# Hybrid layer step: window attention, cross attention, SSD scan, output projection

A Trainium2 kernel in Tile, and a series of changes to it. Each change is traced through the code, then its result is given.

The kernel normalises the tokens into `hTh` and `hTl`, projects them with split high and low weights on the tensor engine, and runs window attention, cross attention, a convolution and a chunked state-space scan. The prompt results go to `cat_d`, and a two-stage output projection accumulates into the `yo` tiles before the final norm. Issue order is set in Python: `drive` interleaves a main generator with items from the `fill` queue, `ahead` runs the `prepare` of the next items, and `later` with `spend` resumes background generators such as `sample_ssm` when enough nominal time has passed. On-chip buffers are tagged slots in pools opened and closed as a stack on each side, left and right, and the waits between engines follow from the traced reads and writes of each tile.

## The inputs

The reference program's inputs, by name, type and shape:

~~~text
x_prompt: float32 [1, 1024, 1024]
x_sample: float32 [8, 1, 1024]
mem_prompt: float32 [1, 256, 1024]
cache_win_k: float32 [1, 8, 2048, 8, 64]
cache_win_v: float32 [1, 8, 2048, 8, 64]
cache_mem_k: float32 [1, 8, 256, 4, 128]
cache_mem_v: float32 [1, 8, 256, 4, 128]
state_conv: float32 [1, 8, 3, 2048]
state_ssm: float32 [1, 8, 16, 64, 128]
pos_sample: int32 [8, 1]
ln_g: float32 [1, 1024]
w_in: float32 [1, 1024, 6160]
conv_w: float32 [1, 4, 2048]
conv_b: float32 [1, 2048]
dt_bias: float32 [1, 16]
a_log: float32 [1, 16]
d_skip: float32 [1, 16]
ssd_norm_g: float32 [1, 1024]
mem_norm_g: float32 [1, 1024]
w_mem_kv: float32 [1, 1024, 1024]
w_out: float32 [1, 2048, 1024]
final_norm_g: float32 [1024]
~~~

## The kernel

This version passes the check below. Parts that the changes do not touch are left out, as marked.

~~~python
import math
from collections import deque
from contextlib import ExitStack
import numpy as np
import concourse.bass as bass
import concourse.tile as tile
from concourse import mybir
from concourse._compat import with_exitstack
F32 = mybir.dt.float32
F32R = mybir.dt.float32r
I32 = mybir.dt.int32
AF = mybir.ActivationFunctionType
ALU = mybir.AluOpType
AX = mybir.AxisListType
PSUM = bass.MemoryType.PSUM
DRAM = bass.MemoryType.DRAM
P = 128
D = 1024
S = 1024
NB = 8
NT = S // P
KT = D // P
TOK = S + NB
CH = TOK // 3
EPS = 1e-6
BIG = 1.0e30
HUGE = 3.0e38
C_Z, C_X, C_B, C_C, C_DT = 0, 1024, 2048, 2560, 3072
C_Q, C_K, C_V, C_GA, C_QC, C_GC = 3088, 3600, 4112, 4624, 5136, 5648
@with_exitstack
def hybrid_step(ctx: ExitStack, tc: tile.TileContext, i, o, dbg=None):
    nc = tc.nc
    PE, ACT, DVE, POOL, SP = nc.tensor, nc.scalar, nc.vector, nc.gpsimd, nc.sync
    const = ctx.enter_context(tc.tile_pool(name="const", bufs=1))
    dram = ctx.enter_context(tc.tile_pool(name="dram", bufs=1, space=DRAM))
    phase = {}
    def psum_phase(name, **bufs):
        if phase:
            phase["guard"].__exit__(None, None, None)
        phase["guard"] = tc.tile_pool(name="psum" + name, bufs=1, space=PSUM, reuse_waits="tile")
        phase["pool"], phase["bufs"] = phase["guard"].__enter__(), bufs
    def bank(tag, name):
        return phase["pool"].tile([P, 512], F32, tag=tag, name=name, bufs=phase["bufs"][tag])
    psum_phase("A", acc=4, tp=2, o=2)
    def load(name, shape, dt=F32, src=None, pool=const):
        t = pool.tile(shape, dt, tag=name, name=name)
        SP.dma_start(t, i[name] if src is None else src)
        return t
    def as32(ap):
        return ap.bitcast(F32)
    def split(h, l, src, hi=ACT, lo=POOL, mid=None):
        if hi is ACT:
            ACT.copy(h, src)
        else:
            hi.tensor_copy(h, src)
        lo.tensor_tensor(l, src, as32(h), op=ALU.subtract)
    ident = load("ident", [P, P])
    identr = const.tile([P, P], F32R, tag="identr", name="identr")
    ACT.copy(identr, ident)
    nhalf = const.tile([P, 1], F32, tag="nhalf", name="nhalf")
    POOL.memset(nhalf, -0.5)
    def rstd(out, ss, n, scale, eps):
        POOL.tensor_scalar(out, ss, scale, eps, op0=ALU.mult, op1=ALU.add)
        POOL.tensor_tensor(out, out, nhalf[:n], op=ALU.pow)
    guards = {}
    def open_pool(name, side="left"):
        guards[name] = tc.tile_pool(name=name, bufs=1, side=side, reuse_waits="tile")
        return guards[name].__enter__()
    def close_pool(*names):
        for name in names:
            guards.pop(name).__exit__(None, None, None)
# ... lines 72 to 74 left out
    def add(name, prepare, work, bar=False):
        fill.append([name, prepare, work, None, bar])
    def spend(ns):
        now[0] += ns
        for b in list(background):
            if now[0] >= b[0]:
                wait = next(b[1], None)
                if wait is None:
                    background.remove(b)
                else:
                    b[0] = now[0] + wait
    def ahead(most=2):
        for n, x in enumerate(list(fill)[:most]):
            if x[3] is None and not (n and fill[0][4] and fill[0][0] != "weights"):
                x[3] = (x[1](),)
    def step():
        while item or fill:
            if not item:
                ahead()
                x = fill.popleft()
                item.append((x[0], x[2](*x[3])))
            ns = next(item[0][1], None)
            if ns is not None:
                spend(ns)
                return ns
            finished.add(item.pop()[0])
        return 0
    def until(name):
        while name not in finished:
            if not step():
                assert name in finished, name
    def drain():
        while step():
            pass
    def drive(main, ratio):
        owed = 0.0
        for ns in main:
            owed += -ns if ns < 0 else ns * ratio
            if ns > 0:
                spend(ns)
            while owed > 0:
                ns = step()
                if not ns:
                    owed = 0.0
                owed -= ns
    def later(ns, work):
        background.append([now[0] + ns, work])
    def settle():
        while background:
            b = min(background)
            now[0] = max(now[0], b[0])
            spend(0)
    small = ctx.enter_context(tc.tile_pool(name="small", bufs=1))
    sm_ = lambda shape, tag: small.tile(shape, F32, tag=tag, name=tag)
# ... lines 129 to 131 left out
    cat_d = dram.tile([2, NT, P, 8, P], F32, tag="cat_d", name="cat_d")
    z_d = dram.tile([8, P, S], F32, tag="z_d", name="z_d")
    hp_ = open_pool("hpool", "right")
    hTh = hp_.tile([P, KT, TOK], F32R, tag="hTh", name="hTh")
    hTl = hp_.tile([P, KT, TOK], F32R, tag="hTl", name="hTl")
# ... lines 137 to 141 left out
    def wpiece(name, src, n, dst=None):
        raw = wp_.tile([P, 2, 512], F32, tag="raw", name="raw_" + name, bufs=3)
        for ap, off in src:
            SP.dma_start(raw[:, :, off:off + ap.shape[1]], ap.rearrange("(k p) n -> p k n", p=P))
        h = wp_.tile([P, 2, 512], F32R, tag="wh", name="wh_" + name, bufs=6)
        l = wp_.tile([P, 2, 512], F32R, tag="wl", name="wl_" + name, bufs=6)
        split(h[:, :, :n], l[:, :, :n], raw[:, :, :n], lo=DVE)
        return h, l
    def wslot(name, cols, w=None):
        w = i["w_in"] if w is None else w
        out = []
        for j in range(4):
            off, src = 0, []
            for c0, n in cols:
                src.append((w[256 * j:256 * j + 256, c0:c0 + n], off))
                off += n
            out.append(wpiece(f"{name}{j}", src, off))
        return out
    def tok_major(ps, slot, xh, xl, n=512):
        for kt in range(KT):
            wh, wl = (t[:, kt % 2, :n] for t in slot[kt // 2])
            a, b = xh(kt), xl(kt)
            PE.matmul(ps, lhsT=a, rhs=wh, start=(kt == 0), stop=False)
            PE.matmul(ps, lhsT=a, rhs=wl, start=False, stop=False)
            PE.matmul(ps, lhsT=b, rhs=wh, start=False, stop=(kt == KT - 1))
    low = [DVE]
    def fslot(name, c0, n=P, w=None):
        raw = w2_.tile([P, KT, P], F32, tag="fraw", name="raw_" + name, bufs=2)[:, :, :n]
        SP.dma_start(raw, (i["w_in"] if w is None else w)[:, c0:c0 + n].rearrange("(k p) n -> p k n", p=P))
        h = w2_.tile([P, KT, P], F32R, tag="fwh", name="wh_" + name, bufs=2)[:, :, :n]
        l = w2_.tile([P, KT, P], F32R, tag="fwl", name="wl_" + name, bufs=2)[:, :, :n]
        split(h, l, raw, lo=low[0])
        return h, l
    q_d = dram.tile([S, 512], F32, tag="q_d", name="q_d")
    def gain(name, pool):
        t = pool.tile([P, D], F32, tag="gain", name=name)
        SP.dma_start(t, i[name].unsqueeze(0).to_broadcast([P, D]))
        return t
    def norm_T(pool, name, src, n, g, dh, dl):
        x = pool.tile([P, D], F32, tag="x", name="x_" + name, bufs=2)[:n]
        SP.dma_start(x, src)
        xs = pool.tile([P, D], F32, tag="xs", name="xs_" + name, bufs=2)[:n]
        ss = pool.tile([P, 1], F32, tag="ss", name="ss_" + name, bufs=2)[:n]
        ACT.activation(xs, x, AF.Square, accum_out=ss)
        rs = pool.tile([P, 1], F32, tag="rs", name="rs_" + name, bufs=2)[:n]
# ... lines 187 to 196 left out
    def rope(out, x, n, c, s, eng):
        t = xp_.tile([P, 4, 8, 8], F32, tag="ropet", name="ropet")[:n]
        cb, sb = (v.unsqueeze(1).to_broadcast([n, 8, 8]) for v in (c, s))
        x1, x2 = x[:, :, 0:8], x[:, :, 8:16]
        eng.tensor_tensor(t[:, 0], x1, cb, op=ALU.mult)
        eng.tensor_tensor(t[:, 1], x2, sb, op=ALU.mult)
        eng.tensor_tensor(t[:, 2], x2, cb, op=ALU.mult)
        eng.tensor_tensor(t[:, 3], x1, sb, op=ALU.mult)
        eng.tensor_tensor(out[:, :, 0:8], t[:, 0], t[:, 1], op=ALU.subtract)
        eng.tensor_tensor(out[:, :, 8:16], t[:, 2], t[:, 3], op=ALU.add)
    pos = load("pos_sample", [NB, 1], I32, pool=xc_)
    inv = load("inv", [NB, 8], src=i["inv"].unsqueeze(0).to_broadcast([NB, 8]), pool=xc_)
    posf = xc_.tile([NB, 1], F32, tag="posf", name="posf")
    DVE.tensor_copy(posf, pos)
    ang = xc_.tile([NB, 8], F32, tag="ang", name="ang")
    DVE.tensor_scalar(ang, inv, posf, None, op0=ALU.mult)
    turn = xc_.tile([NB, 8], F32, tag="turn", name="turn")
    turni = xc_.tile([NB, 8], I32, tag="turni", name="turni")
# ... lines 215 to 217 left out
    red = xc_.tile([NB, 8], F32, tag="red", name="red")
# ... lines 219 to 223 left out
    for sign in (1.0, -1.0):
        over = xc_.tile([NB, 8], F32, tag=f"over{sign}", name="over")
# ... lines 226 to 228 left out
    sin_s = xc_.tile([NB, 8], F32, tag="sin_s", name="sin_s")
    cos_s = xc_.tile([NB, 8], F32, tag="cos_s", name="cos_s")
    halfpi = xc_.tile([NB, 1], F32, tag="halfpi", name="halfpi")
    POOL.memset(halfpi, math.pi / 2)
    ACT.activation(sin_s, red, AF.Sin)
    neg = xc_.tile([NB, 8], F32, tag="neg", name="neg")
# ... lines 235 to 237 left out
    def norm_chunk(T):
        cs = slice(T * P, T * P + P) if T < NT else slice(S, TOK)
        src = i["x_prompt"][cs] if T < NT else i["x_sample"]
        norm_T(xp_, f"{T}", src, cs.stop - cs.start, ln_g, hTh[:, :, cs], hTl[:, :, cs])
    norm_chunk(0)
    qs_d = dram.tile([NB, 512], F32, tag="qs_d", name="qs_d")
    for name, c0, out, row in (("q", C_Q, q_d, qs_d), ("k", C_K, o["win_k"], o["win_k_s"]), ("v", C_V, o["win_v"], o["win_v_s"])):
        slot = wslot(name, [(c0, 512)])
        for T in range(NT + 1):
# ... lines 247 to 252 left out
            t = xp_.tile([P, 512], F32, tag="qkv", name=f"{name}sb{T}", bufs=2)[:n]
# ... lines 254 to 270 left out
    selr = small.tile([32, 16], F32R, tag="selr", name="selr")
# ... lines 272 to 277 left out
    def memory_kv():
        mth = xp_.tile([P, KT, 256], F32R, tag="mth", name="mth")
        mtl = xp_.tile([P, KT, 256], F32R, tag="mtl", name="mtl")
# ... lines 281 to 284 left out
        for f in range(8):
# ... lines 286 to 292 left out
            t = xp_.tile([P, 256], F32, tag="mkv", name=f"mkv{f}", bufs=2)
            DVE.tensor_copy(t, ps)
            SP.dma_start(o["mem_k" if f < 4 else "mem_v"][:, f % 4], t)
    def feature_tile(name, c0, done, m=P):
        def work(wh, wl):
            for c in range(3):
                ps = bank("acc", f"{name}_{c}")[:m, :CH]
                cs = slice(c * CH, (c + 1) * CH)
                for kt in range(KT):
                    PE.matmul(ps, lhsT=wh[:, kt], rhs=hTh[:, kt, cs], start=(kt == 0), stop=False)
                    PE.matmul(ps, lhsT=wl[:, kt], rhs=hTh[:, kt, cs], start=False, stop=False)
                    PE.matmul(ps, lhsT=wh[:, kt], rhs=hTl[:, kt, cs], start=False, stop=(kt == KT - 1))
                    if kt == KT - 1:
                        done(ps, c, cs)
                    yield 437.0
        add(name, lambda: fslot(name, c0, m), lambda slot: work(*slot))
    def gate(acc, key, kt, gs, name):
        def done(ps, c, cs):
            t = gp_.tile([P, CH], F32, tag="gt", name=f"gt_{name}{c}", bufs=2)
            g = gp_.tile([P, CH], F32, tag="gg", name=f"gg_{name}{c}", bufs=3)
# ... lines 313 to 323 left out
    def z_tile(f):
        zs_ = []
        def done(ps, c, cs):
            if c == 0:
                zs_.append(gp_.tile([P, S], F32, tag="z", name=f"z{f}"))
            z = zs_[0]
            t = gp_.tile([P, CH], F32, tag="gt", name=f"tz{f}{c}", bufs=2)
            ACT.activation(t, ps, AF.Tanh, scale=0.5)
            n = min(cs.stop, S) - cs.start
            DVE.scalar_tensor_tensor(z[:, cs.start:cs.start + n], t[:, :n], 1.0, ps[:, :n], op0=ALU.add, op1=ALU.mult)
            if n < CH:
                DVE.scalar_tensor_tensor(zs[:, f], t[:, n:], 1.0, ps[:, n:], op0=ALU.add, op1=ALU.mult)
                SP.dma_start(z_d[f], z)
        feature_tile(f"z{f}", C_Z + P * f, done)
    def sample_attention(b_, name, H, sets, q_rows, rows_k, rows_v, scale, new, out):
        hd, R = 512 // H, NB * H
        t_ = lambda shape, tag, bufs=1: b_.tile(shape, F32, tag=tag, name=tag + name, bufs=bufs)
        wide = lambda tag, bufs: b_.tile([P, 512], F32, tag=tag, name=tag + name, bufs=bufs)
# ... lines 342 to 352 left out
        W = sets * P + (NB if new else 0)
# ... lines 354 to 399 left out
        def load_v(n):
            if n < len(order):
                g, s_, c = order[n]
                tiles[n] = wide("kt", 5)
                SP.dma_start(tiles[n], rows_v(4 * g + c, s_))
# ... lines 405 to 426 left out
    CS = 128 ** -0.5
# ... lines 428 to 430 left out
    def sample_cross(b_):
        qc_d = dram.tile([NB, 512], F32, tag="qc_d", name="qc_d")
        tp = bank("tp", "qcT")
        for c in range(4):
            PE.transpose(tp[:NB, c * P:(c + 1) * P], qcs[:, c], ident)
        qcr = b_.tile([NB, 512], F32, tag="qcr", name="qcr")
        DVE.tensor_copy(qcr, tp[:NB])
        SP.dma_start(qc_d, qcr)
        mem = lambda a: lambda b, s_: a[b, s_ * P:(s_ + 1) * P]
        yield from sample_attention(b_, "m", 4, 2, qc_d, mem(ck), mem(cv), CS, None, oXs)
    def samples():
        yield from sample_attention(sa_, "w", 8, 3, qs_d, win(wk), win(wv), 0.125, (o["win_k_s"], o["win_v_s"], 3.0), oAs)
        while "qc3" not in finished:
            yield 1000.0
        yield from sample_cross(sa_)
# ... lines 446 to 453 left out
    mkh = cp_.tile([P, 4, 256], F32R, tag="mkh", name="mkh")
    mkl = cp_.tile([P, 4, 256], F32R, tag="mkl", name="mkl")
    mvs = cp_.tile([P, 2, 4, P], F32, tag="mvs", name="mvs")
    q_c, cacc = {}, {}
    def q_tile(c):
        def done(ps, n, cs):
            if n == 0:
                q_c[c] = [cp_.tile([P, S], F32R, tag=t, name=f"{t}{c}", bufs=4) for t in ("qch", "qcl")]
            qh, ql = q_c[c]
            e = min(cs.stop, S) - cs.start
            split(qh[:, cs.start:cs.start + e], ql[:, cs.start:cs.start + e], ps[:, :e], lo=DVE)
            if e < CH:
                DVE.tensor_copy(qcs[:, c], ps[:, e:])
        feature_tile(f"qc{c}", C_QC + P * c, done)
    def cross_attention():
        units = [(c, b, t) for c in range(4) for b in range(2) for t in range(2)]
        ps, pts, N = {}, {}, len(units)
        for n in range(N + 3):
            if n < N:
# ... lines 473 to 476 left out
                mx = cp_.tile([P, 3, 2], F32, tag="cmx", name=f"cmx{n}", bufs=4)
                p = ps[n] = cp_.tile([P, 2, 256], F32, tag="cp", name=f"cp{n}", bufs=3)
                for k in range(2):
                    T = 4 * b + 2 * t + k
# ... lines 481 to 492 left out
            if 2 <= n < N + 2:
                c, b, t = units[n - 2]
                if t == 0:
                    pts[c, b] = cp_.tile([P, 2, 512], F32, tag="cpt", name=f"cpt{c}{b}", bufs=2)
# ... lines 497 to 503 left out
            if n >= 3 and units[n - 3][2] == 1:
# ... lines 505 to 509 left out
                if b == 0:
                    cacc[c] = ca_.tile([P, S], F32, tag="cacc", name=f"cacc{c}", bufs=4)
# ... lines 512 to 517 left out
    for f in range(8):
        t = cp_.tile([P, 256], F32, tag="mkr", name=f"mkr{f}", bufs=2)
# ... lines 520 to 541 left out
    ml_d = dram.tile([4, 96, P], F32, tag="ml_d", name="ml_d")
    w_d = dram.tile([4, 3, 2, S], F32, tag="w_d", name="w_d")
    aacc = {}
    kl, halves = [], [slice(64 * h, 64 * h + 64) for h in range(2)]
    for h in range(2):
        kl.append(ap_.tile([P, S], F32R, tag=f"kl{h}", name=f"kl{h}"))
        POOL.memset(as32(kl[h][halves[1 - h]]), 0.0)
    def window_attention(hp):
        hs = slice(hp * P, (hp + 1) * P)
        big = lambda tag, dt=F32, bufs=1: ap_.tile([P, S], dt, tag=tag, name=f"{tag}_{hp}", bufs=bufs)
# ... lines 552 to 554 left out
        for c in range(2):
            rows = slice(512 * c, 512 * c + 512)
            raws.append([ap_.tile([P, 4, 2, 64], F32, tag=t, name=f"{t}_{hp}{c}", bufs=2) for t in ("qt", "kt")])
            for t, src in zip(raws[c], (q_d[:, hs], win_k)):
                SP.dma_start(t, src[rows].rearrange("(c p) (h d) -> p c h d", p=P, h=2))
        for c in range(2):
            rows, (qt, kt) = slice(512 * c, 512 * c + 512), raws[c]
            qs4 = ap_.tile([P, 4, 4, 64], F32R, tag="qs4", name=f"qs4_{hp}{c}")
            ks4 = ap_.tile([P, 4, 2, 2, 64], F32R, tag="ks4", name=f"ks4_{hp}{c}")
            kls = ap_.tile([P, 4, 2, 64], F32R, tag="kls", name=f"kls_{hp}{c}")
# ... lines 565 to 582 left out
        v1, v2, v3 = (ap_.tile([P, 8, P], F32, tag=f"v{n}", name=f"v{n}_{hp}") for n in range(3))
# ... lines 584 to 587 left out
        ml = ap_.tile([P, 2, 2, 3, 8], F32, tag="ml", name=f"ml_{hp}")
# ... lines 589 to 601 left out
        for n in range(N + 4):
            if n < N:
# ... lines 604 to 610 left out
                for h in range(2):
                    sm = ap_.tile([P, 256], F32, tag="sm", name=f"sm_{hp}{n}{h}", bufs=3)[:, :w]
# ... lines 613 to 615 left out
                    p = ps[n, h] = ap_.tile([P, 256], F32, tag="p", name=f"p_{hp}{n}{h}", bufs=6)
                    ACT.activation(p[:, :w], sm, AF.Exp, scale=-1.0, bias=mx, accum_out=den)
                yield 430.0
            if 2 <= n < N + 2:
                k = len(units[n - 2][4])
                tp = bank("tp", f"pT_{hp}{n}").rearrange("p (h k) -> p h k", h=2)
                pt = pts[n - 2] = ap_.tile([P, 2, 256], F32, tag="pt", name=f"pt_{hp}{n}", bufs=3)
# ... lines 623 to 649 left out
        mlT = ap_.tile([96, P], F32, tag="mlT", name=f"mlT_{hp}", bufs=1)
        DVE.tensor_copy(mlT, tp[:96, :P])
        SP.dma_start(ml_d[hp], mlT)
        rb = ap_.tile([16, 2, 3, P], F32, tag="rb", name=f"rb_{hp}", bufs=1)
# ... lines 654 to 659 left out
        nat = ap_.tile([16, 2, 3, P], F32, tag="nat", name=f"nat_{hp}", bufs=1)
# ... lines 661 to 664 left out
        mm = ap_.tile([16, P], F32, tag="mm", name=f"mm_{hp}", bufs=1)
        wt = ap_.tile([16, 3, P], F32, tag="wt", name=f"wt_{hp}", bufs=1)
# ... lines 667 to 677 left out
        for r in range(3):
            wb = ap_.tile([P, S], F32, tag="wb", name=f"wb_{hp}{r}", bufs=2)
# ... lines 680 to 685 left out
    def projections(names):
        for name in names.split():
            n = int(name[-1])
            if name[0] == "z":
                z_tile(n)
            else:
                feature_tile(name, C_GA + P * n, gate(aacc, f"att{n}", n, gsA[:, n], f"a{n}"))
    for hp, names in enumerate(("z1 z2", "z3 ga0", "z4 ga1 z5", "ga2 z6 z7")):
        projections(names)
        drive(window_attention(hp), (1.2, 1.1, 1.0, 0.8)[hp])
    projections("ga3")
    drain()
    DVE.tensor_tensor(catAXs[:, :4], oAs, gsA, op=ALU.mult)
    DVE.tensor_tensor(catAXs[:, 4:], oXs, gsX, op=ALU.mult)
    close_pool("apool", "gp")
    psum_phase("C", acc=2, sc=2, tp=2, o=2)
    zp_ = open_pool("zpool")
    sc_ = open_pool("scpool")
    cvB_ = open_pool("convB")
    cv_ = open_pool("conv", "right")
    dp_ = open_pool("dpool")
    one = lambda shape, tag, dt=F32: sc_.tile(shape, dt, tag=tag, name=tag)
    tmp = lambda shape, tag, dt=F32: dp_.tile(shape, dt, tag=tag, name=tag)
    dtT = tmp([32, TOK], "dtT")
    dt, acs, dtd, cd = one([P, 9, 16], "dt"), *(one([P, 8, 16], n) for n in ("acs", "dtd", "cd"))
    rows = one([32, S], "rows", F32R)
    flat = lambda t: t.rearrange("p t h -> p (t h)")
    def dt_slot():
        raw = w2_.tile([P, KT, P], F32, tag="fraw", name="raw_dt", bufs=2)[:, :, :16]
        SP.dma_start(raw, i["w_in"][:, C_DT:C_DT + 16].rearrange("(k p) n -> p k n", p=P))
        w = w2_.tile([P, KT, P], F32R, tag="fwh", name="w_dt", bufs=2)[:, :, :32]
        split(w[:, :, :16], w[:, :, 16:], raw, lo=DVE)
        return w
    def dt_raw(w):
        for c in range(3):
            ps = bank("acc", f"dt_{c}")[:32, :CH]
            cs = slice(c * CH, (c + 1) * CH)
            for kt in range(KT):
                PE.matmul(ps, lhsT=w[:, kt], rhs=hTh[:, kt, cs], start=(kt == 0), stop=False)
                PE.matmul(ps, lhsT=w[:, kt], rhs=hTl[:, kt, cs], start=False, stop=(kt == KT - 1))
                yield 290.0
            ACT.copy(dtT[:, cs], ps)
        later(800.0, dt_work())
# ... lines 729 to 775 left out
    ss_d = dram.tile([4, S], F32, tag="ss_d", name="ss_d")
    rs_d = dram.tile([4, S], F32, tag="rs_d", name="rs_d")
    def conv_tile(ft, pool, key):
        state = []
        def done(ps, c, cs):
            if c == 0:
                state.append(cv_.tile([P, 3 + TOK], F32, tag="xb", name=f"xb{ft}", bufs=2))
                POOL.memset(state[0][:, 0:3], 0.0)
            xb = state[0]
            ACT.copy(xb[:, 3 + cs.start:3 + cs.stop], ps)
            if c < 2:
                return
            POOL.tensor_copy(cvp[:, ft], xb[:, S:S + 3])
            POOL.tensor_copy(xsr[:, ft], xb[:, 3 + S:])
            xc = xconv[key] = pool.tile([P, S], F32, tag=key[0], name=f"xc{ft}")
            ACT.activation(xc, xb[:, 3:3 + S], AF.Identity, scale=cw[:, ft, 3:4], bias=cb[:, ft:ft + 1])
            for k in range(3):
                DVE.scalar_tensor_tensor(xc, xb[:, k:k + S], cw[:, ft, k:k + 1], xc, op0=ALU.mult, op1=ALU.add)
            for b in range(2):
                half = slice(512 * b, 512 * b + 512)
                t = cv_.tile([P, 512], F32, tag="tanh", name=f"th{ft}{b}")
                ACT.activation(t, xc[:, half], AF.Tanh)
                DVE.scalar_tensor_tensor(xc[:, half], t, 1.0, xc[:, half], op0=ALU.add, op1=ALU.mult)
        feature_tile(f"conv{ft}", C_X + P * ft, done)
    xconv = {}
    def conv_group(g):
        pool = (cv_, cvB_)[g % 2]
        for key, ft in (("xB", 8 + g), ("x0", 2 * g), ("xC", 12 + g), ("x1", 2 * g + 1)):
            conv_tile(ft, pool, (key, g))
    def ssd_group(g):
        Bt, Ct = xconv["xB", g], xconv["xC", g]
        xt = [xconv["x0", g], xconv["x1", g]]
        zt = {}
        for f in (2 * g, 2 * g + 1):
            zt[f] = zp_.tile([P, S], F32, tag="zt", name=f"zt{f}", bufs=3)
            SP.dma_start(zt[f], z_d[f])
        hs = slice(4 * g, 4 * g + 4)
        bc64 = lambda t, n=4: t.unsqueeze(2).to_broadcast([P, n, 64])
        cols = lambda T: slice(T * P, (T + 1) * P)
        halves = [slice(512 * b, 512 * b + 512) for b in range(2)]
        xds, xes, bts, sts, cbms, ms, cxs, st = {}, {}, {}, {}, {}, {}, {}, None
        sts[0] = None
        for k in range(13):
            if k < 8:
                T, c = k, cols(k)
                tp = bank("tp", f"xT{g}{T}")
                for n, t in enumerate((xt[0], xt[1], Bt)):
                    PE.transpose(tp[:, cols(n)], t[:, c], ident)
                x4 = tp[:, :256].rearrange("p (h d) -> p h d", h=4)
                xds[T] = sp_.tile([P, 4, 64], F32, tag="xdt", name=f"xdt{g}{T}", bufs=8)
                DVE.tensor_tensor(xds[T], x4, bc64(dt[:, T, hs]), op=ALU.mult)
                xes[T] = sp_.tile([P, 4, 64], F32, tag="xdd", name=f"xdd{g}{T}", bufs=3)
                DVE.tensor_tensor(xes[T], x4, bc64(dtd[:, T, hs]), op=ALU.mult)
                bts[T] = sp_.tile([P, P], F32, tag="bt", name=f"bt{g}{T}", bufs=3)
                ACT.copy(bts[T], tp[:, 256:384])
                yield 327.0
            if k in (1, 5):
# ... lines 833 to 837 left out
                cbms[b] = sp_.tile([P, 4, P], F32, tag="cbm", name=f"cbm{g}{b}", bufs=2)
                DVE.tensor_tensor(cbms[b], cbp.rearrange("p (t l) -> p t l", t=4), tri.unsqueeze(1).to_broadcast([P, 4, P]), op=ALU.mult)
                yield 872.0
            if k >= 5:
# ... lines 842 to 847 left out
                for n in range(4):
                    T = 4 * b + n
# ... lines 850 to 853 left out
                if j == 1:
                    f = 2 * g + jp
                    yt = sp_.tile([P, 512], F32, tag="yt", name=f"yt{g}{u}")
# ... lines 857 to 859 left out
            if 2 <= k < 10:
# ... lines 861 to 864 left out
                m = ms[u] = sp_.tile([P, 4, P], F32, tag="m", name=f"m{g}{u}", bufs=4)
# ... lines 866 to 869 left out
                cx = cxs[u] = sp_.tile([P, 512], F32, tag="cx", name=f"cx{g}{u}", bufs=3)
# ... lines 871 to 873 left out
            if 2 <= k < 10:
                T = k - 2
                sn = bank("tp", f"sn{g}{T}")[:, :256]
                PE.matmul(sn, lhsT=bts.pop(T), rhs=xes.pop(T).rearrange("p h d -> p (h d)"), start=True, stop=True)
                new = sp_.tile([P, 4, 64], F32, tag="st", name=f"st{g}{T}", bufs=8)
# ... lines 879 to 881 left out
                else:
                    stc = sp_.tile([P, 4, 64], F32, tag="stc", name=f"stc{g}{T}")
# ... lines 884 to 890 left out
        so = sp_.tile([P, 256], F32, tag="so", name=f"so{g}", bufs=1)
# ... lines 892 to 894 left out
    def group_norm(g, zt):
        sqs = {}
        for b in range(2):
            for f in range(2):
                sqs[b, f] = zp_.tile([P, 512], F32, tag="sq", name=f"sq{g}{b}{f}", bufs=4)
# ... lines 900 to 908 left out
        sr = zp_.tile([P, 256], F32, tag="sr", name=f"sr{g}", bufs=1)
# ... lines 910 to 912 left out
        rs = zp_.tile([P, 8], F32, tag="rs", name=f"rs{g}", bufs=1)
        SP.dma_start(rs, ss_d[g].rearrange("(p n) -> p n", n=8))
        POOL.tensor_scalar(rs, rs, 1.0 / 256, 4 * EPS, op0=ALU.mult, op1=ALU.add)
        POOL.tensor_tensor(rs, rs, nhalf.to_broadcast([P, 8]), op=ALU.pow)
        SP.dma_start(rs_d[g].rearrange("(p n) -> p n", n=8), rs)
        for b in range(2):
            half = slice(512 * b, 512 * b + 512)
            rb = zp_.tile([P, 512], F32, tag="rsb", name=f"rsb{g}{b}", bufs=1)
            SP.dma_start(rb, rs_d[g, half].unsqueeze(0).to_broadcast([P, 512]))
            for f in (2 * g, 2 * g + 1):
                DVE.scalar_tensor_tensor(zt[f][:, half], zt[f][:, half], ng[:, f:f + 1], rb, op0=ALU.mult, op1=ALU.mult)
        for f in (2 * g, 2 * g + 1):
            SP.dma_start(cat_d[1, :, :, f].rearrange("t p n -> p t n"), zt[f].rearrange("p (t n) -> p t n", n=P))
    add("dt", dt_slot, dt_raw)
    conv_group(0)
    until("conv1")
    settle()
    close_pool("dpool")
    sp_ = open_pool("spool")
    for g in range(3):
        conv_group(g + 1)
        until(f"conv{9 + g}")
        drive(ssd_group(g), (1.5, 1.5, 2.6)[g])
    drain()
    SP.dma_start(o["conv"], cvp)
    close_pool("conv", "w2", "hpool")
    ow = open_pool("ow", "right")
    op1 = open_pool("op1", "right")
    N1 = 4
    yo = [op1.tile([P, D], F32, tag=f"yo{T}", name=f"yo{T}") for T in range(N1)]
    pieces = {}
    def out_piece(stage, half, q):
        r0 = 1024 * (1 - stage) + 256 * q
        raw = ow.tile([P, 2, 512], F32, tag="oraw", name=f"oraw{stage}{half}{q}", bufs=2)
        SP.dma_start(raw, i["w_out"][r0:r0 + 256, 512 * half:512 * half + 512].rearrange("(k p) n -> p k n", p=P))
        wh = ow.tile([P, 2, 512], F32R, tag="owh", name=f"owh{stage}{half}{q}", bufs=8)
        wl = ow.tile([P, 2, 512], F32R, tag="owl", name=f"owl{stage}{half}{q}", bufs=8)
        split(wh, wl, raw, lo=DVE)
        pieces[half, q] = wh, wl
    def out_chunk(stage, *Ts, fin=None):
        rows = lambda T: P if T < NT else NB
        def prepare():
            out = []
            for T in Ts:
                n = rows(T)
                big = "" if T < NT else "s"
                xh = ow.tile([P, 8, n], F32R, tag="oxh" + big, name=f"oxh{stage}{T}", bufs=2 if T < NT else 1)
                xl = ow.tile([P, 8, n], F32R, tag="oxl" + big, name=f"oxl{stage}{T}", bufs=2 if T < NT else 1)
                if T < NT:
                    ct = ow.tile([P, 8, P], F32, tag="oct", name=f"oct{stage}{T}", bufs=2)
                    SP.dma_start(ct, cat_d[stage, T])
                else:
                    ct = catSs if stage else catAXs
                split(xh, xl, ct, lo=DVE)
                out.append((xh, xl))
            return out
        def load_x(T):
            SP.dma_start(yo[T][:rows(T)], i["x_prompt"][T * P:T * P + P] if T < NT else i["x_sample"])
        def work(xs):
            if stage == 0:
                for T in Ts:
                    load_x(T)
            for half in range(2):
                ps = [bank("acc", f"op{stage}{T}{half}")[:rows(T)] for T in Ts]
                steps = [(kt, n) for kt in range(8) for n in range(len(Ts))]
                if half:
                    steps.sort(key=lambda x: x[1])
                for kt, n in steps:
                        T = Ts[n]
                        if half and n and kt == 0:
                            ahead(1 + (stage == 0 and T == NT))
                        wh, wl = (t[:, kt % 2] for t in pieces[half, kt // 2])
                        xh, xl = xs[n]
                        PE.matmul(ps[n], lhsT=xh[:, kt], rhs=wh, start=(kt == 0), stop=False)
                        PE.matmul(ps[n], lhsT=xh[:, kt], rhs=wl, start=False, stop=False)
                        PE.matmul(ps[n], lhsT=xl[:, kt], rhs=wh, start=False, stop=(kt == 7))
                        if kt == 7:
                            v = yo[T][:rows(T), 512 * half:512 * half + 512]
                            DVE.tensor_tensor(v, v, ps[n], op=ALU.add)
                        yield 640.0
            if stage == 1:
                for T in Ts:
                    n, y = rows(T), yo[T][:rows(T)]
                    ss = fin.tile([P, 2], F32, tag="oss", name=f"oss{T}", bufs=2)[:n]
                    for half in range(2):
                        sq = fin.tile([P, 512], F32, tag="osq", name=f"osq{T}{half}", bufs=2)[:n]
                        ACT.activation(sq, y[:, 512 * half:512 * half + 512], AF.Square, accum_out=ss[:, half:half + 1])
                    POOL.tensor_tensor(ss[:, 0:1], ss[:, 0:1], ss[:, 1:2], op=ALU.add)
                    rstd(ss[:, 0:1], ss[:, 0:1], n, 1.0 / D, EPS)
                    DVE.scalar_tensor_tensor(y, y, ss[:, 0:1], fg[:n], op0=ALU.mult, op1=ALU.mult)
                    SP.dma_start(o["y"][T * P:T * P + n] if T < NT else o["y_s"], y)
        add(f"out{stage}{Ts[-1]}", prepare, work, len(Ts) > 1)
    out_chunk(0, 0, 1)
    for T in range(2, N1):
        out_chunk(0, T)
    for q in range(4):
        out_piece(0, 0, q)
    ahead()
    for q in range(4):
        out_piece(0, 1, q)
    drive(ssd_group(3), 1.9)
    close_pool("spool", "convB", "scpool")
    def sample_ssm(b_):
        t_ = lambda shape, tag, bufs=1: b_.tile(shape, F32, tag=tag, name=tag, bufs=bufs)
        sv = load("state_conv", [P, 16, NB, 3], pool=b_)
        new = t_([P, 16, NB, 3], "svn")
        POOL.tensor_copy(new[:, :, :, 0:2], sv[:, :, :, 1:3])
        POOL.tensor_copy(new[:, :, :, 2], xsr)
        SP.dma_start(o["conv_s"], new)
        u, t = t_([P, 16, NB], "svu"), t_([P, 16, NB], "svt")
        bc = lambda ap: ap.to_broadcast([P, 16, NB])
        DVE.tensor_tensor(u, xsr, bc(cw[:, :, 3:4]), op=ALU.mult)
        DVE.tensor_tensor(u, u, bc(cb.unsqueeze(2)), op=ALU.add)
        for k in range(3):
            DVE.tensor_tensor(t, sv[:, :, :, k], bc(cw[:, :, k:k + 1]), op=ALU.mult)
# ... lines 1028 to 1030 left out
        xs_d = dram.tile([NB, 2048], F32, tag="xs_d", name="xs_d")
        dt_d = dram.tile([NB, 16], F32, tag="dt_d", name="dt_d")
        y_d = dram.tile([NB, 1024], F32, tag="y_d", name="y_d")
# ... lines 1034 to 1043 left out
        x, dtc, na, dk = t_([P, 64], "sx"), t_([P, 1], "sdt"), t_([P, 1], "sna"), t_([P, 1], "sdk")
        bt, ct = t_([P, P], "sB"), t_([P, P], "sC")
        for b in range(NB):
            r = slice(16 * b, 16 * b + 16)
            SP.dma_start(x[r], xs_d[b, 0:1024].rearrange("(h p) -> h p", h=16))
            SP.dma_start(bt[r], xs_d[b, 1024:1536].rearrange("(g n) -> g n", g=4).unsqueeze(1).to_broadcast([4, 4, P]))
            SP.dma_start(ct[r], xs_d[b, 1536:2048].rearrange("(g n) -> g n", g=4).unsqueeze(1).to_broadcast([4, 4, P]))
        SP.dma_start(dtc, dt_d.rearrange("b (h o) -> (b h) o", o=1))
        SP.dma_start(na, i["a_log"].rearrange("(h o) -> h o", o=1).unsqueeze(0).to_broadcast([NB, 16, 1]))
        SP.dma_start(dk, i["d_skip"].rearrange("(h o) -> h o", o=1).unsqueeze(0).to_broadcast([NB, 16, 1]))
        ACT.activation(na, na, AF.Exp)
        DVE.tensor_tensor(na, na, dtc, op=ALU.mult)
        ACT.activation(na, na, AF.Exp, scale=-1.0)
        xd, ys = t_([P, 64], "sxd"), t_([P, 64], "sys")
        DVE.tensor_scalar(xd, x, dtc, None, op0=ALU.mult)
        n8 = 8
        for q in range(64 // n8):
            r = slice(n8 * q, n8 * q + n8)
            wide = [P, n8, P]
            h, w = t_(wide, "sh", 2), t_(wide, "sw", 2)
            SP.dma_start(h, i["state_ssm"][:, r])
            POOL.tensor_tensor(w, xd[:, r].unsqueeze(2).to_broadcast(wide), bt.unsqueeze(1).to_broadcast(wide), op=ALU.mult)
            DVE.scalar_tensor_tensor(h, h, na, w, op0=ALU.mult, op1=ALU.add)
            SP.dma_start(o["ssm_s"][:, r], h)
            POOL.tensor_tensor(w, h, ct.unsqueeze(1).to_broadcast(wide), op=ALU.mult)
            DVE.tensor_reduce(ys[:, r], w, axis=AX.X, op=ALU.add)
        DVE.scalar_tensor_tensor(ys, x, dk, ys, op0=ALU.mult, op1=ALU.add)
        SP.dma_start(y_d.rearrange("b (h p) -> (b h) p", p=64), ys)
        yr = t_([NB, 1024], "yr")
        SP.dma_start(yr, y_d)
        yield 60000.0
        tp = bank("tp", "ysT")
        for k in range(8):
            PE.transpose(tp[:, NB * k:NB * k + NB], yr[:, k * P:(k + 1) * P], ident[:NB, :NB])
        yz, sq = t_([P, 8, NB], "yz"), t_([P, 8, NB], "ysq")
        DVE.tensor_tensor(yz, tp[:, :64].rearrange("p (f b) -> p f b", b=NB), zs, op=ALU.mult)
        DVE.tensor_tensor(sq, yz, yz, op=ALU.mult)
        yield 2000.0
        ps = bank("tp", "yss")
        PE.matmul(ps[:, :64], lhsT=ones, rhs=sq.rearrange("p f b -> p (f b)"), start=True, stop=True)
        rs, ss = t_([P, 4, NB], "yrs"), t_([P, 8, NB], "yss")
        DVE.tensor_copy(ss, ps[:, :64].rearrange("p (f b) -> p f b", b=NB))
        ssv = ss.rearrange("p (g f) b -> p g f b", f=2)
        DVE.tensor_tensor(rs, ssv[:, :, 0], ssv[:, :, 1], op=ALU.add)
        POOL.tensor_scalar(rs, rs, 1.0 / 256, 4 * EPS, op0=ALU.mult, op1=ALU.add)
        POOL.tensor_tensor(rs, rs, nhalf.unsqueeze(2).to_broadcast([P, 4, NB]), op=ALU.pow)
        yzv = yz.rearrange("p (g f) b -> p g f b", f=2)
        DVE.tensor_tensor(yzv, yzv, rs.unsqueeze(2).to_broadcast([P, 4, 2, NB]), op=ALU.mult)
# ... lines 1092 to 1094 left out
    yo += [op2.tile([P, D], F32, tag=f"yo{T}", name=f"yo{T}") for T in range(N1, NT + 1)]
    b_ = open_pool("bpool")
    later(0, sample_ssm(b_))
    for Ts in ((4,), (5,), (6,), (7, NT)):
        out_chunk(0, *Ts)
    def next_weights(_):
        for half in range(2):
            for q in range(4):
                out_piece(1, half, q)
        yield from ()
    add("weights", lambda: None, next_weights, True)
    for Ts in ((0, 1), (2,), (3,), (4,), (5,), (6,), (7,), (NT,)):
        out_chunk(1, *Ts, fin=op2)
    until("out16")
    settle()
    drain()
    close_pool("bpool", "op2", "zpool", "op1", "ow")
    phase["guard"].__exit__(None, None, None)
IN_SHAPES = ["x_prompt", "x_sample", "mem_prompt", "cache_win_k", "cache_win_v", "cache_mem_k", "cache_mem_v",
             "state_conv", "state_ssm", "pos_sample", "ln_g", "w_in", "conv_w", "conv_b", "dt_bias", "a_log",
             "d_skip", "ssd_norm_g", "mem_norm_g", "w_mem_kv", "w_out", "final_norm_g"]
OUTS = {
    "y": (S, D), "y_s": (NB, D), "win_k": (S, 512), "win_v": (S, 512), "mem_k": (P, 4, 256), "mem_v": (P, 4, 256),
    "conv": (P, 16, 3), "ssm": (1024, 128), "win_k_s": (NB, 512), "win_v_s": (NB, 512),
    "conv_s": (P, 16, NB, 3), "ssm_s": (P, 64, 128),
}
def feature_tiles(a):
    a = a.reshape(a.shape[:-1] + (a.shape[-1] // P, P))
    return np.ascontiguousarray(np.moveaxis(a, (-1, -2), (0, 1)))
def arrays_in(inp):
    a = {n: np.asarray(inp[n]) for n in IN_SHAPES}
    out = {
        "x_prompt": a["x_prompt"][0], "x_sample": a["x_sample"][:, 0], "mem_prompt": a["mem_prompt"][0],
        "cache_win_k": a["cache_win_k"].reshape(NB, 2048, 512), "cache_win_v": a["cache_win_v"].reshape(NB, 2048, 512),
        "cache_mem_k": a["cache_mem_k"].reshape(NB, 256, 512), "cache_mem_v": a["cache_mem_v"].reshape(NB, 256, 512),
        "state_conv": feature_tiles(a["state_conv"][0]), "state_ssm": a["state_ssm"].reshape(P, 64, 128),
        "pos_sample": a["pos_sample"], "ln_g": a["ln_g"][0], "w_in": a["w_in"][0],
        "conv_w": feature_tiles(a["conv_w"][0]), "conv_b": feature_tiles(a["conv_b"][0]),
        "dt_bias": a["dt_bias"][0], "a_log": a["a_log"][0], "d_skip": a["d_skip"][0],
        "ssd_norm_g": feature_tiles(a["ssd_norm_g"][0]), "mem_norm_g": a["mem_norm_g"][0],
        "w_mem_kv": a["w_mem_kv"][0], "w_out": a["w_out"][0], "final_norm_g": a["final_norm_g"],
    }
    inv = (500000.0 ** (-np.arange(8) / 8.0)).astype(np.float32)
    ang = (np.arange(S, dtype=np.float32)[:, None] * inv).astype(np.float64)
    lay = lambda t: np.ascontiguousarray(t.astype(np.float32).reshape(NT, P, 8).transpose(1, 0, 2))
    out["cos"], out["sin"], out["inv"] = lay(np.cos(ang)), lay(np.sin(ang)), inv
    out["ident"] = np.eye(P, dtype=np.float32)
    off = np.arange(P)[:, None] + P - np.arange(256)[None]
    out["mask1"] = np.where((off >= 0) & (off <= P), 0.0, -BIG).astype(np.float32)
    off = np.arange(P)[:, None] - np.arange(P)[None]
    out["mask3"] = np.where((off >= 0) & (off % 2 == 0), 0.0, -BIG).astype(np.float32)
    row = np.arange(P) % 32
    for H in (8, 4):
        out[f"hmask{H}"] = (row[:, None] == np.arange(512)[None] // (512 // H)).astype(np.float32)
    out["selb"] = (np.arange(P)[:, None] // 32 == np.arange(4)[None]).astype(np.float32)
    out["eyen"] = np.where(np.eye(NB) > 0, 0.0, -BIG).astype(np.float32)
    out["tri"] = np.triu(np.ones((P, P), np.float32))
    out["sel"] = np.tile(np.eye(16, dtype=np.float32), (2, 1))
    return {n: np.ascontiguousarray(v) for n, v in out.items()}
def kernel(**inputs):
    import concourse.bacc as bacc
    from concourse.bass_utils import run_bass_kernel_spmd
    nc = bacc.Bacc("TRN2", target_bir_lowering=False, num_devices=1)
    arrays = arrays_in(inputs)
    i = {n: nc.dram_tensor(n, a.shape, mybir.dt.from_np(a.dtype), kind="ExternalInput").ap() for n, a in arrays.items()}
    o = {n: nc.dram_tensor("o_" + n, s, F32, kind="ExternalOutput").ap() for n, s in OUTS.items()}
    with tile.TileContext(nc) as tc:
        hybrid_step(tc, i, o)
    r = run_bass_kernel_spmd(nc, [arrays], core_ids=[0]).results[0]
    r = {n: np.asarray(r["o_" + n]) for n in OUTS}
    conv = r["conv"].transpose(2, 1, 0).reshape(1, 1, 3, 2048)
    conv_s = r["conv_s"].transpose(2, 3, 1, 0).reshape(1, NB, 3, 2048)
    mem = lambda a: np.ascontiguousarray(a.transpose(2, 1, 0)).reshape(1, 1, 256, 4, 128)
    return (
        r["y"].reshape(1, S, D), r["y_s"].reshape(NB, 1, D),
        r["win_k"].reshape(1, 1, S, 8, 64), r["win_v"].reshape(1, 1, S, 8, 64),
        mem(r["mem_k"]), mem(r["mem_v"]),
        np.ascontiguousarray(conv), r["ssm"].reshape(1, 1, 16, 64, 128),
        r["win_k_s"].reshape(1, NB, 1, 8, 64), r["win_v_s"].reshape(1, NB, 1, 8, 64),
        np.ascontiguousarray(conv_s), r["ssm_s"].reshape(1, NB, 16, 64, 128),
    )
~~~

## The check

Each version is built for the chip and then run in the instruction-level simulator with its race detector on. The run must end, and the outputs must be finite and agree with the reference within bounds. A version can fail by a data race (a PSUM bank conflict among them), a semaphore race, a deadlock, NaN or inf, wrong values, a read of memory that it has not written, or a refusal by the build. The simulator fills memory that was never written with NaN and refuses most reads of bytes that still belong to an earlier tile. Tile gives a tile its slot at its first write; tiles of one tag take their slots in the order in which the code first writes them, while other ready work may be reordered; a deadlock over slots is found when the kernel is built.

## Change 1, to the kernel above

~~~diff
--- before.py
+++ after.py
@@ -1057,21 +1057,26 @@
         xd, ys = t_([P, 64], "sxd"), t_([P, 64], "sys")
         DVE.tensor_scalar(xd, x, dtc, None, op0=ALU.mult)
         n8 = 8
-        for q in range(64 // n8):
-            r = slice(n8 * q, n8 * q + n8)
-            wide = [P, n8, P]
-            h, w = t_(wide, "sh", 2), t_(wide, "sw", 2)
-            SP.dma_start(h, i["state_ssm"][:, r])
-            POOL.tensor_tensor(w, xd[:, r].unsqueeze(2).to_broadcast(wide), bt.unsqueeze(1).to_broadcast(wide), op=ALU.mult)
-            DVE.scalar_tensor_tensor(h, h, na, w, op0=ALU.mult, op1=ALU.add)
-            SP.dma_start(o["ssm_s"][:, r], h)
-            POOL.tensor_tensor(w, h, ct.unsqueeze(1).to_broadcast(wide), op=ALU.mult)
-            DVE.tensor_reduce(ys[:, r], w, axis=AX.X, op=ALU.add)
+        wide, hw, nq = [P, n8, P], {}, 64 // n8
+        for k in range(nq + 2):
+            if k < nq:
+                hw[k] = h, w = t_(wide, "sh", 2), t_(wide, "sw", 3)
+                r = slice(n8 * k, n8 * k + n8)
+                SP.dma_start(h, i["state_ssm"][:, r])
+                POOL.tensor_tensor(w, xd[:, r].unsqueeze(2).to_broadcast(wide), bt.unsqueeze(1).to_broadcast(wide), op=ALU.mult)
+            if 1 <= k <= nq:
+                h, w = hw[k - 1]
+                DVE.scalar_tensor_tensor(h, h, na, w, op0=ALU.mult, op1=ALU.add)
+                SP.dma_start(o["ssm_s"][:, n8 * (k - 1):n8 * k], h)
+                POOL.tensor_tensor(w, h, ct.unsqueeze(1).to_broadcast(wide), op=ALU.mult)
+            if k >= 2:
+                DVE.tensor_reduce(ys[:, n8 * (k - 2):n8 * (k - 1)], hw.pop(k - 2)[1], axis=AX.X, op=ALU.add)
+            yield 4600.0
         DVE.scalar_tensor_tensor(ys, x, dk, ys, op0=ALU.mult, op1=ALU.add)
         SP.dma_start(y_d.rearrange("b (h p) -> (b h) p", p=64), ys)
         yr = t_([NB, 1024], "yr")
         SP.dma_start(yr, y_d)
-        yield 60000.0
+        yield 3000.0
         tp = bank("tp", "ysT")
         for k in range(8):
             PE.transpose(tp[:, NB * k:NB * k + NB], yr[:, k * P:(k + 1) * P], ident[:NB, :NB])
~~~

The change software-pipelines the state loop of `sample_ssm` over three steps, with three `sw` slots, a yield per step and a shorter wait after the loop. Two things are to be checked: whether every `sh` and `sw` tile has had its last read before a later step's tile takes its slot, and whether `sample_ssm` writes `catSs` before the stage 1 `prepare` for `NT` splits it.

In step `k` the tiles `h` and `w` of index k are first written, `h` by its load and `w` by a `POOL` product. `sh` has two slots, so tile k takes the slot of tile k-2. Its store to `o["ssm_s"]` and its read by `POOL.tensor_tensor(w, h, ...)` were issued in step k-1. `sw` has three slots, so tile k takes the slot of tile k-3, whose `DVE.tensor_reduce` was also issued in step k-1. No first write waits on an instruction issued after it.

The step that ends `out16` calls `ahead()`, which runs the `NT` item's `prepare` before `settle()`. From `later(0, sample_ssm(b_))` that is at least 80 + 112 = 192 fill steps of 640. `spend` rounds each wait up to whole steps: ten waits of 4600 take 80, 3000 takes 5 and 2000 takes 4, which makes 89. The kernel above keeps the needed order with 94 + 4 = 98. The fill items and the other lines of `sample_ssm` are unchanged, so `catSs` is written sooner than there, ahead of `prepare`.

Verdict: it passes the check.

Result: the version passed the check.

## Change 2, on top of change 1

This one passes the check and is taken as given; later changes start from it.

~~~diff
--- before.py
+++ after.py
@@ -700,6 +700,7 @@
     close_pool("apool", "gp")
     psum_phase("C", acc=2, sc=2, tp=2, o=2)
     zp_ = open_pool("zpool")
+    cvA_ = open_pool("convA")
     sc_ = open_pool("scpool")
     cvB_ = open_pool("convB")
     cv_ = open_pool("conv", "right")
@@ -799,7 +800,7 @@
         feature_tile(f"conv{ft}", C_X + P * ft, done)
     xconv = {}
     def conv_group(g):
-        pool = (cv_, cvB_)[g % 2]
+        pool = (cvA_, cvB_)[g % 2]
         for key, ft in (("xB", 8 + g), ("x0", 2 * g), ("xC", 12 + g), ("x1", 2 * g + 1)):
             conv_tile(ft, pool, (key, g))
     def ssd_group(g):
@@ -929,43 +930,34 @@
     settle()
     close_pool("dpool")
     sp_ = open_pool("spool")
-    for g in range(3):
-        conv_group(g + 1)
-        until(f"conv{9 + g}")
-        drive(ssd_group(g), (1.5, 1.5, 2.6)[g])
-    drain()
-    SP.dma_start(o["conv"], cvp)
-    close_pool("conv", "w2", "hpool")
-    ow = open_pool("ow", "right")
-    op1 = open_pool("op1", "right")
     N1 = 4
-    yo = [op1.tile([P, D], F32, tag=f"yo{T}", name=f"yo{T}") for T in range(N1)]
+    yo = []
     pieces = {}
     def out_piece(stage, half, q):
         r0 = 1024 * (1 - stage) + 256 * q
-        raw = ow.tile([P, 2, 512], F32, tag="oraw", name=f"oraw{stage}{half}{q}", bufs=2)
+        raw = out["ow"].tile([P, 2, 512], F32, tag="oraw", name=f"oraw{stage}{half}{q}", bufs=2)
         SP.dma_start(raw, i["w_out"][r0:r0 + 256, 512 * half:512 * half + 512].rearrange("(k p) n -> p k n", p=P))
-        wh = ow.tile([P, 2, 512], F32R, tag="owh", name=f"owh{stage}{half}{q}", bufs=8)
-        wl = ow.tile([P, 2, 512], F32R, tag="owl", name=f"owl{stage}{half}{q}", bufs=8)
+        wh = out["ow"].tile([P, 2, 512], F32R, tag="owh", name=f"owh{stage}{half}{q}", bufs=8)
+        wl = out["ow"].tile([P, 2, 512], F32R, tag="owl", name=f"owl{stage}{half}{q}", bufs=8)
         split(wh, wl, raw, lo=DVE)
         pieces[half, q] = wh, wl
     def out_chunk(stage, *Ts, fin=None):
         rows = lambda T: P if T < NT else NB
         def prepare():
-            out = []
+            x = []
             for T in Ts:
                 n = rows(T)
                 big = "" if T < NT else "s"
-                xh = ow.tile([P, 8, n], F32R, tag="oxh" + big, name=f"oxh{stage}{T}", bufs=2 if T < NT else 1)
-                xl = ow.tile([P, 8, n], F32R, tag="oxl" + big, name=f"oxl{stage}{T}", bufs=2 if T < NT else 1)
+                xh = out["ow"].tile([P, 8, n], F32R, tag="oxh" + big, name=f"oxh{stage}{T}", bufs=2 if T < NT else 1)
+                xl = out["ow"].tile([P, 8, n], F32R, tag="oxl" + big, name=f"oxl{stage}{T}", bufs=2 if T < NT else 1)
                 if T < NT:
-                    ct = ow.tile([P, 8, P], F32, tag="oct", name=f"oct{stage}{T}", bufs=2)
+                    ct = out["ow"].tile([P, 8, P], F32, tag="oct", name=f"oct{stage}{T}", bufs=2)
                     SP.dma_start(ct, cat_d[stage, T])
                 else:
                     ct = catSs if stage else catAXs
                 split(xh, xl, ct, lo=DVE)
-                out.append((xh, xl))
-            return out
+                x.append((xh, xl))
+            return x
         def load_x(T):
             SP.dma_start(yo[T][:rows(T)], i["x_prompt"][T * P:T * P + P] if T < NT else i["x_sample"])
         def work(xs):
@@ -979,6 +971,8 @@
                     steps.sort(key=lambda x: x[1])
                 for kt, n in steps:
                         T = Ts[n]
+                        if stage == 0 and half == 0 and kt == 4:
+                            load_x(T)
                         if half and n and kt == 0:
                             ahead(1 + (stage == 0 and T == NT))
                         wh, wl = (t[:, kt % 2] for t in pieces[half, kt // 2])
@@ -1002,14 +996,28 @@
                     DVE.scalar_tensor_tensor(y, y, ss[:, 0:1], fg[:n], op0=ALU.mult, op1=ALU.mult)
                     SP.dma_start(o["y"][T * P:T * P + n] if T < NT else o["y_s"], y)
         add(f"out{stage}{Ts[-1]}", prepare, work, len(Ts) > 1)
-    out_chunk(0, 0, 1)
-    for T in range(2, N1):
-        out_chunk(0, T)
-    for q in range(4):
-        out_piece(0, 0, q)
-    ahead()
-    for q in range(4):
-        out_piece(0, 1, q)
+    out = {}
+    def open_out(_):
+        SP.dma_start(o["conv"], cvp)
+        close_pool("conv", "w2", "hpool")
+        out["ow"] = open_pool("ow", "right")
+        yo.extend(cvA_.tile([P, D], F32, tag=t, name=f"yo{T}") for T, t in enumerate(("xB", "x0", "xC", "x1")))
+        out_chunk(0, 0, 1)
+        for T in range(2, N1):
+            out_chunk(0, T)
+        for q in range(4):
+            out_piece(0, 0, q)
+        ahead()
+        for q in range(4):
+            out_piece(0, 1, q)
+        yield from ()
+    for g in range(3):
+        conv_group(g + 1)
+        if g == 2:
+            add("open", lambda: None, open_out, True)
+        until(f"conv{9 + g}")
+        drive(ssd_group(g), (1.5, 1.5, 2.0)[g])
+    until("open")
     drive(ssd_group(3), 1.9)
     close_pool("spool", "convB", "scpool")
     def sample_ssm(b_):
@@ -1113,7 +1121,7 @@
     until("out16")
     settle()
     drain()
-    close_pool("bpool", "op2", "zpool", "op1", "ow")
+    close_pool("bpool", "op2", "convA", "zpool", "ow")
     phase["guard"].__exit__(None, None, None)
 IN_SHAPES = ["x_prompt", "x_sample", "mem_prompt", "cache_win_k", "cache_win_v", "cache_mem_k", "cache_mem_v",
              "state_conv", "state_ssm", "pos_sample", "ln_g", "w_in", "conv_w", "conv_b", "dt_bias", "a_log",
~~~

## Change 3, on top of change 2

~~~diff
--- before.py
+++ after.py
@@ -961,9 +961,6 @@
         def load_x(T):
             SP.dma_start(yo[T][:rows(T)], i["x_prompt"][T * P:T * P + P] if T < NT else i["x_sample"])
         def work(xs):
-            if stage == 0:
-                for T in Ts:
-                    load_x(T)
             for half in range(2):
                 ps = [bank("acc", f"op{stage}{T}{half}")[:rows(T)] for T in Ts]
                 steps = [(kt, n) for kt in range(8) for n in range(len(Ts))]
@@ -1065,21 +1062,16 @@
         xd, ys = t_([P, 64], "sxd"), t_([P, 64], "sys")
         DVE.tensor_scalar(xd, x, dtc, None, op0=ALU.mult)
         n8 = 8
-        wide, hw, nq = [P, n8, P], {}, 64 // n8
-        for k in range(nq + 2):
-            if k < nq:
-                hw[k] = h, w = t_(wide, "sh", 2), t_(wide, "sw", 3)
-                r = slice(n8 * k, n8 * k + n8)
-                SP.dma_start(h, i["state_ssm"][:, r])
-                POOL.tensor_tensor(w, xd[:, r].unsqueeze(2).to_broadcast(wide), bt.unsqueeze(1).to_broadcast(wide), op=ALU.mult)
-            if 1 <= k <= nq:
-                h, w = hw[k - 1]
-                DVE.scalar_tensor_tensor(h, h, na, w, op0=ALU.mult, op1=ALU.add)
-                SP.dma_start(o["ssm_s"][:, n8 * (k - 1):n8 * k], h)
-                POOL.tensor_tensor(w, h, ct.unsqueeze(1).to_broadcast(wide), op=ALU.mult)
-            if k >= 2:
-                DVE.tensor_reduce(ys[:, n8 * (k - 2):n8 * (k - 1)], hw.pop(k - 2)[1], axis=AX.X, op=ALU.add)
-            yield 4600.0
+        for q in range(64 // n8):
+            r = slice(n8 * q, n8 * q + n8)
+            wide = [P, n8, P]
+            h, w = t_(wide, "sh", 2), t_(wide, "sw", 2)
+            SP.dma_start(h, i["state_ssm"][:, r])
+            POOL.tensor_tensor(w, xd[:, r].unsqueeze(2).to_broadcast(wide), bt.unsqueeze(1).to_broadcast(wide), op=ALU.mult)
+            DVE.scalar_tensor_tensor(h, h, na, w, op0=ALU.mult, op1=ALU.add)
+            SP.dma_start(o["ssm_s"][:, r], h)
+            POOL.tensor_tensor(w, h, ct.unsqueeze(1).to_broadcast(wide), op=ALU.mult)
+            DVE.tensor_reduce(ys[:, r], w, axis=AX.X, op=ALU.add)
         DVE.scalar_tensor_tensor(ys, x, dk, ys, op0=ALU.mult, op1=ALU.add)
         SP.dma_start(y_d.rearrange("b (h p) -> (b h) p", p=64), ys)
         yr = t_([NB, 1024], "yr")
~~~

The change drops the `load_x` calls at the start of `work`, leaving those at `kt == 4`, and returns the `sample_ssm` state loop to its unpipelined form without yields. Two things are to be checked: whether the remaining `load_x` fills each `yo[T]` exactly once before its first add, and whether the loop, with two slots each for `sh` and `sw`, can always obtain its next slot.

The remaining call stands under `if stage == 0 and half == 0 and kt == 4:`. In half 0 `steps` names each `T` of the item once with `kt` 4, so each of the nine `yo[T]` gets one load. The order is by `kt`, so a one-tile item loads at position 4 and adds at position 7, and `(0, 1)` loads at 8 and 9 and adds at 14 and 15. The load fills all 1024 columns, so the add of half 1 also finds its columns written. For `yo0` to `yo3` this load is the first write, and it waits there for the release of the `cvA_` slot.

Each pass over `q` first writes one `h` and one `w` and issues all their uses in the same pass: the update of `h`, its store, the second product into `w` and the reduction into `ys`. With two slots per tag, pass q needs the slots of pass q-2, all of whose accesses are already issued. No instruction waits on a later pass. Without the ten yields the printed waits fall from 89 fill steps to 5 + 4 = 9, so the rest of `sample_ssm` is issued sooner.

Verdict: it passes the check.

Result: the version passed the check.

## Change 4, on top of change 2

~~~diff
--- before.py
+++ after.py
@@ -707,7 +707,7 @@
     dp_ = open_pool("dpool")
     one = lambda shape, tag, dt=F32: sc_.tile(shape, dt, tag=tag, name=tag)
     tmp = lambda shape, tag, dt=F32: dp_.tile(shape, dt, tag=tag, name=tag)
-    dtT = tmp([32, TOK], "dtT")
+    dtT = zp_.tile([P, TOK], F32, tag="zt", name="dtT", bufs=3)[:32]
     dt, acs, dtd, cd = one([P, 9, 16], "dt"), *(one([P, 8, 16], n) for n in ("acs", "dtd", "cd"))
     rows = one([32, S], "rows", F32R)
     flat = lambda t: t.rearrange("p t h -> p (t h)")
@@ -808,7 +808,7 @@
         xt = [xconv["x0", g], xconv["x1", g]]
         zt = {}
         for f in (2 * g, 2 * g + 1):
-            zt[f] = zp_.tile([P, S], F32, tag="zt", name=f"zt{f}", bufs=3)
+            zt[f] = zp_.tile([P, TOK], F32, tag="zt", name=f"zt{f}", bufs=3)[:, :S]
             SP.dma_start(zt[f], z_d[f])
         hs = slice(4 * g, 4 * g + 4)
         bc64 = lambda t, n=4: t.unsqueeze(2).to_broadcast([P, n, 64])
@@ -956,14 +956,24 @@
                 else:
                     ct = catSs if stage else catAXs
                 split(xh, xl, ct, lo=DVE)
-                x.append((xh, xl))
+                xt = None
+                if stage == 1:
+                    xt = fin.tile([P, D], F32, tag="ox", name=f"ox{T}", bufs=2)[:n]
+                    SP.dma_start(xt, i["x_prompt"][T * P:T * P + P] if T < NT else i["x_sample"])
+                    POOL.tensor_tensor(yo[T][:n], yo[T][:n], xt, op=ALU.add)
+                x.append((xh, xl, xt))
             return x
-        def load_x(T):
-            SP.dma_start(yo[T][:rows(T)], i["x_prompt"][T * P:T * P + P] if T < NT else i["x_sample"])
+        def norm(T, sq):
+            n, y = rows(T), yo[T][:rows(T)]
+            ss = fin.tile([P, 2], F32, tag="oss", name=f"oss{T}", bufs=2)[:n]
+            for half in range(2):
+                hs = slice(512 * half, 512 * half + 512)
+                ACT.activation(sq[:, hs], y[:, hs], AF.Square, accum_out=ss[:, half:half + 1])
+            POOL.tensor_tensor(ss[:, 0:1], ss[:, 0:1], ss[:, 1:2], op=ALU.add)
+            rstd(ss[:, 0:1], ss[:, 0:1], n, 1.0 / D, EPS)
+            DVE.scalar_tensor_tensor(y, y, ss[:, 0:1], fg[:n], op0=ALU.mult, op1=ALU.mult)
+            SP.dma_start(o["y"][T * P:T * P + n] if T < NT else o["y_s"], y)
         def work(xs):
-            if stage == 0:
-                for T in Ts:
-                    load_x(T)
             for half in range(2):
                 ps = [bank("acc", f"op{stage}{T}{half}")[:rows(T)] for T in Ts]
                 steps = [(kt, n) for kt in range(8) for n in range(len(Ts))]
@@ -971,30 +981,22 @@
                     steps.sort(key=lambda x: x[1])
                 for kt, n in steps:
                         T = Ts[n]
-                        if stage == 0 and half == 0 and kt == 4:
-                            load_x(T)
                         if half and n and kt == 0:
                             ahead(1 + (stage == 0 and T == NT))
                         wh, wl = (t[:, kt % 2] for t in pieces[half, kt // 2])
-                        xh, xl = xs[n]
+                        xh, xl, _ = xs[n]
                         PE.matmul(ps[n], lhsT=xh[:, kt], rhs=wh, start=(kt == 0), stop=False)
                         PE.matmul(ps[n], lhsT=xh[:, kt], rhs=wl, start=False, stop=False)
                         PE.matmul(ps[n], lhsT=xl[:, kt], rhs=wh, start=False, stop=(kt == 7))
                         if kt == 7:
                             v = yo[T][:rows(T), 512 * half:512 * half + 512]
-                            DVE.tensor_tensor(v, v, ps[n], op=ALU.add)
+                            if stage == 0:
+                                ACT.copy(v, ps[n])
+                            else:
+                                DVE.tensor_tensor(v, v, ps[n], op=ALU.add)
+                                if half:
+                                    norm(T, xs[n][2])
                         yield 640.0
-            if stage == 1:
-                for T in Ts:
-                    n, y = rows(T), yo[T][:rows(T)]
-                    ss = fin.tile([P, 2], F32, tag="oss", name=f"oss{T}", bufs=2)[:n]
-                    for half in range(2):
-                        sq = fin.tile([P, 512], F32, tag="osq", name=f"osq{T}{half}", bufs=2)[:n]
-                        ACT.activation(sq, y[:, 512 * half:512 * half + 512], AF.Square, accum_out=ss[:, half:half + 1])
-                    POOL.tensor_tensor(ss[:, 0:1], ss[:, 0:1], ss[:, 1:2], op=ALU.add)
-                    rstd(ss[:, 0:1], ss[:, 0:1], n, 1.0 / D, EPS)
-                    DVE.scalar_tensor_tensor(y, y, ss[:, 0:1], fg[:n], op0=ALU.mult, op1=ALU.mult)
-                    SP.dma_start(o["y"][T * P:T * P + n] if T < NT else o["y_s"], y)
         add(f"out{stage}{Ts[-1]}", prepare, work, len(Ts) > 1)
     out = {}
     def open_out(_):
@@ -1010,13 +1012,14 @@
         ahead()
         for q in range(4):
             out_piece(0, 1, q)
-        yield from ()
+        for _ in range(80):
+            yield 500.0
     for g in range(3):
         conv_group(g + 1)
         if g == 2:
             add("open", lambda: None, open_out, True)
         until(f"conv{9 + g}")
-        drive(ssd_group(g), (1.5, 1.5, 2.0)[g])
+        drive(ssd_group(g), (1.8, 1.8, 4.0)[g])
     until("open")
     drive(ssd_group(3), 1.9)
     close_pool("spool", "convB", "scpool")
@@ -1171,7 +1174,7 @@
     arrays = arrays_in(inputs)
     i = {n: nc.dram_tensor(n, a.shape, mybir.dt.from_np(a.dtype), kind="ExternalInput").ap() for n, a in arrays.items()}
     o = {n: nc.dram_tensor("o_" + n, s, F32, kind="ExternalOutput").ap() for n, s in OUTS.items()}
-    with tile.TileContext(nc) as tc:
+    with tile.TileContext(nc, schedule_with_timeline_sim=True) as tc:
         hybrid_step(tc, i, o)
     r = run_bass_kernel_spmd(nc, [arrays], core_ids=[0]).results[0]
     r = {n: np.asarray(r["o_" + n]) for n in OUTS}
~~~

The change puts `dtT` in a `zt` slot, copies stage 0 sums into `yo`, adds the input in stage 1's `prepare`, pads `open_out` with yields, and schedules with the timeline simulator. Two things are to be checked: whether each `yo` tile's first `ACT.copy` follows `ssd_group(2)`'s last read of its `cvA_` slot, and whether `prepare` adds `xt` only after both stage 0 halves of `yo[T]` are written.

`yo0` to `yo3` share the single slots of `cvA_` with `xc10`, `xc4`, `xc14` and `xc5`. Their first access is now `ACT.copy(v, ps[n])` at `kt == 7` of half 0, which only writes `v`. The slot is given at that write, after the release of the earlier tile, and the release counts every read by `ssd_group(2)`, whenever issued. `open_out` also yields 80 times 500 before its item ends, so `out01` is popped only after those yields.

`prepare` of stage 1 is reached through `ahead`. The first one, for tiles 0 and 1, is called inside `out08` by `ahead(1 + (stage == 0 and T == NT))`, which looks at `weights` and `out11`. By then `out01` is finished, so both `ACT.copy` calls for each of `yo[0]` and `yo[1]` are issued. Every other stage 1 `prepare` is called after `weights` is popped, and `weights` follows `out08`, the last stage 0 item. The `POOL` add reads the `yo[T]` columns that the two copies wrote, so the traced dependency makes it wait for both halves.

Verdict: it passes the check.

Result: the version passed the check.
